# Scan phase: the two masked-product stages merged into one on half-height operands, with the block-diagonal copies removed

A Trainium2 kernel in raw Bass, reviewed for correctness before it was run.

## The reference

~~~python
import jax, jax.numpy as jnp
from jax import lax
import numpy as np
D_MODEL = 2048
BATCH = 1
SEQ = 512
DEPTH = 1
HEAD_DIM = 64
ATTN_GROUPS = ((128, 1), (512, 4), (2048, 16))
N_ATTN_GROUPS = len(ATTN_GROUPS)
ATTN_HEADS_PER_GROUP = 8
ATTN_HEADS = N_ATTN_GROUPS * ATTN_HEADS_PER_GROUP
ATTN_WIDTH = ATTN_HEADS * HEAD_DIM
ATTN_OUT_WIDTH = ATTN_HEADS_PER_GROUP * HEAD_DIM
ALIBI_MAX_BIAS = 8.0
RWKV_HEADS = 16
RWKV_WIDTH = RWKV_HEADS * HEAD_DIM
DECAY_LORA = 64
ICLR_LORA = 64
GATE_LORA = 160
N_DIRS = 2
N_BRANCHES = 2
RWKV_IN_WIDTH = 3 * RWKV_WIDTH + DECAY_LORA + ICLR_LORA + GATE_LORA
IN_WIDTH = 3 * ATTN_WIDTH + RWKV_IN_WIDTH + N_BRANCHES * D_MODEL
FFN_HIDDEN = -(-8 * D_MODEL // (3 * 256)) * 256
RMS_EPS = 1e-6
GN_EPS = 64e-5
L2_EPS = 1e-12
NEG_INF = -1e30
kernel_name = 'hybrid_dilated_attn_rwkv7_swiglu'
def rms_norm(t, w, eps=RMS_EPS):
    tf = t.astype(jnp.float32)
    return tf * lax.rsqrt(jnp.mean(tf * tf, axis=-1, keepdims=True) + eps) * w.astype(jnp.float32)
def dilated_band_attention(q, k, v, dilation, half, slopes):
    b, s, h, e = q.shape
    n = s // dilation
    nb = -(-n // half)
    n_pad = nb * half
    def to_residue(t):
        return t.reshape(b, n, dilation, h, e).transpose(0, 2, 3, 1, 4)
    def band(t):
        tp = jnp.pad(t, ((0, 0), (0, 0), (0, 0), (half, n_pad - n + half), (0, 0)))
        tp = tp.reshape(b, dilation, h, nb + 2, half, e)
        return jnp.concatenate([tp[:, :, :, :-2], tp[:, :, :, 1:-1], tp[:, :, :, 2:]], axis=-2)
    qb = jnp.pad(to_residue(q), ((0, 0), (0, 0), (0, 0), (0, n_pad - n), (0, 0)))
    qb = qb.reshape(b, dilation, h, nb, half, e)
    kb = band(to_residue(k))
    vb = band(to_residue(v))
    q_idx = jnp.arange(nb)[:, None] * half + jnp.arange(half)[None, :]
    k_idx = jnp.arange(nb)[:, None] * half - half + jnp.arange(3 * half)[None, :]
    rel = k_idx[:, None, :] - q_idx[:, :, None]
    valid = (jnp.abs(rel) <= half) & (k_idx[:, None, :] >= 0) & (k_idx[:, None, :] < n)
    dist = (jnp.abs(rel) * dilation).astype(jnp.float32)
    scores = jnp.einsum('bdhnqe,bdhnke->bdhnqk', qb, kb)
    scores = scores - slopes[None, None, :, None, None, None] * dist
    scores = jnp.where(valid, scores, NEG_INF)
    m = jnp.max(scores, axis=-1, keepdims=True)
    p = jnp.exp(scores - m)
    den = jnp.sum(p, axis=-1, keepdims=True)
    out = jnp.einsum('bdhnqk,bdhnke->bdhnqe', p, vb) / den
    lse = (m + jnp.log(den))[..., 0]
    out = out.reshape(b, dilation, h, n_pad, e)[:, :, :, :n].transpose(0, 3, 1, 2, 4).reshape(b, s, h, e)
    lse = lse.reshape(b, dilation, h, n_pad)[:, :, :, :n].transpose(0, 3, 1, 2).reshape(b, s, h)
    return out, lse
def token_shift_centred(z, mu_prev, mu_next):
    z_prev = jnp.pad(z, ((0, 0), (1, 0), (0, 0)))[:, :-1]
    z_next = jnp.pad(z, ((0, 0), (0, 1), (0, 0)))[:, 1:]
    return z + mu_prev * (z_prev - z) + mu_next * (z_next - z)
def dir_stack(fwd, bwd):
    return jnp.stack([fwd, jnp.flip(bwd, axis=1)])
def rwkv7_bidir_scan(r, w, k, v, kk, a):
    def step(state, inp):
        r_t, w_t, k_t, v_t, kk_t, a_t = inp
        sa = jnp.einsum('zbhvk,zbhk->zbhv', state, -kk_t)
        state = (state * w_t[..., None, :] + sa[..., :, None] * (kk_t * a_t)[..., None, :]
                 + v_t[..., :, None] * k_t[..., None, :])
        y = jnp.einsum('zbhvk,zbhk->zbhv', state, r_t)
        return state, y
    xs = tuple(jnp.moveaxis(t, 2, 0) for t in (r, w, k, v, kk, a))
    init = jnp.zeros(r.shape[:2] + (RWKV_HEADS, HEAD_DIM, HEAD_DIM), jnp.float32)
    _, y = lax.scan(step, init, xs)
    return jnp.moveaxis(y, 0, 2)
def to_heads(t):
    return t.reshape(t.shape[:-1] + (RWKV_HEADS, HEAD_DIM))
def setup_inputs(seed: int = 0) -> dict:
    key = jax.random.key(seed)
    ks = jax.random.split(key, 26)
    f32 = jnp.float32
    def nrm(k, shape, scale):
        return jax.random.normal(k, shape, f32) * scale
    L, C = DEPTH, RWKV_WIDTH
    ramp = jnp.linspace(-6.0, -1.0, C, dtype=f32)
    return {
        'x': nrm(ks[0], (BATCH, SEQ, D_MODEL), 1.0),
        'norm1_w': 1.0 + nrm(ks[1], (L, D_MODEL), 0.05),
        'w_in': nrm(ks[2], (L, D_MODEL, IN_WIDTH), D_MODEL ** -0.5),
        'b_gate': nrm(ks[3], (L, N_BRANCHES, D_MODEL), 0.1),
        'q_norm_w': 1.0 + nrm(ks[4], (L, HEAD_DIM), 0.05),
        'k_norm_w': 1.0 + nrm(ks[5], (L, HEAD_DIM), 0.05),
        'shift_mu_prev': jax.random.uniform(ks[6], (L, RWKV_IN_WIDTH), f32, 0.0, 0.5),
        'shift_mu_next': jax.random.uniform(ks[7], (L, RWKV_IN_WIDTH), f32, 0.0, 0.5),
        'decay_w0': ramp + nrm(ks[8], (L, N_DIRS, C), 0.1),
        'decay_w2': nrm(ks[9], (L, N_DIRS, DECAY_LORA, C), 0.5 * DECAY_LORA ** -0.5),
        'iclr_a0': nrm(ks[10], (L, N_DIRS, C), 0.1),
        'iclr_a2': nrm(ks[11], (L, N_DIRS, ICLR_LORA, C), 0.5 * ICLR_LORA ** -0.5),
        'gate_g2': nrm(ks[12], (L, GATE_LORA, C), GATE_LORA ** -0.5),
        'k_k': 0.85 + nrm(ks[13], (L, C), 0.05),
        'k_a': 1.0 + nrm(ks[14], (L, C), 0.05),
        'r_k': nrm(ks[15], (L, RWKV_HEADS, HEAD_DIM), 0.1),
        'ln_x_w': 1.0 + nrm(ks[16], (L, C), 0.05),
        'ln_x_b': nrm(ks[17], (L, C), 0.02),
        'w_branch_attn': nrm(ks[18], (L, ATTN_OUT_WIDTH, D_MODEL), ATTN_OUT_WIDTH ** -0.5),
        'w_branch_rwkv': nrm(ks[19], (L, C, D_MODEL), C ** -0.5),
        'w_out': nrm(ks[20], (L, D_MODEL, D_MODEL), D_MODEL ** -0.5),
        'norm2_w': 1.0 + nrm(ks[21], (L, D_MODEL), 0.05),
        'w_ffn_gate': nrm(ks[22], (L, D_MODEL, FFN_HIDDEN), D_MODEL ** -0.5),
        'w_ffn_up': nrm(ks[23], (L, D_MODEL, FFN_HIDDEN), D_MODEL ** -0.5),
        'w_ffn_down': nrm(ks[24], (L, FFN_HIDDEN, D_MODEL), FFN_HIDDEN ** -0.5),
    }
def reference(x, norm1_w, w_in, b_gate, q_norm_w, k_norm_w, shift_mu_prev, shift_mu_next,
              decay_w0, decay_w2, iclr_a0, iclr_a2, gate_g2, k_k, k_a, r_k, ln_x_w, ln_x_b,
              w_branch_attn, w_branch_rwkv, w_out, norm2_w, w_ffn_gate, w_ffn_up, w_ffn_down):
    f32 = jnp.float32
    b, s, _ = x.shape
    slopes = jnp.exp2(-ALIBI_MAX_BIAS * jnp.arange(1, ATTN_HEADS + 1, dtype=f32) / ATTN_HEADS)
    slopes = slopes.reshape(N_ATTN_GROUPS, ATTN_HEADS_PER_GROUP)
    cuts = np.cumsum([3 * ATTN_WIDTH, RWKV_IN_WIDTH]).tolist()
    rwkv_cuts = np.cumsum([RWKV_WIDTH, RWKV_WIDTH, RWKV_WIDTH, DECAY_LORA, ICLR_LORA]).tolist()
    for layer in range(DEPTH):
        h_in = rms_norm(x, norm1_w[layer]).astype(x.dtype)
        z = h_in @ w_in[layer]
        z_attn, z_rwkv, z_gate = jnp.split(z, cuts, axis=-1)
        qkv = z_attn.astype(f32).reshape(b, s, 3, N_ATTN_GROUPS, ATTN_HEADS_PER_GROUP, HEAD_DIM)
        q = rms_norm(qkv[:, :, 0], q_norm_w[layer]) * HEAD_DIM ** -0.5
        kq = rms_norm(qkv[:, :, 1], k_norm_w[layer])
        va = qkv[:, :, 2]
        outs, lses = [], []
        for g, (window, dilation) in enumerate(ATTN_GROUPS):
            o_g, lse_g = dilated_band_attention(q[:, :, g], kq[:, :, g], va[:, :, g],
                                                dilation, window // (2 * dilation), slopes[g])
            outs.append(o_g)
            lses.append(lse_g)
        alpha = jax.nn.softmax(jnp.stack(lses), axis=0)
        o_attn = jnp.sum(alpha[..., None] * jnp.stack(outs), axis=0).reshape(b, s, ATTN_OUT_WIDTH)
        zr = token_shift_centred(z_rwkv.astype(f32), shift_mu_prev[layer], shift_mu_next[layer])
        r, k_raw, v_raw, w_lo, a_lo, g_lo = jnp.split(zr, rwkv_cuts, axis=-1)
        w_log = -jax.nn.softplus(-(decay_w0[layer][:, None, None, :]
                                   + jnp.einsum('bsr,zrc->zbsc', jnp.tanh(w_lo), decay_w2[layer]))) - 0.5
        decay = jnp.exp(-jnp.exp(w_log))
        iclr = jax.nn.sigmoid(iclr_a0[layer][:, None, None, :]
                              + jnp.einsum('bsr,zrc->zbsc', a_lo, iclr_a2[layer]))
        gate = jax.nn.sigmoid(g_lo) @ gate_g2[layer]
        kk = to_heads(k_raw * k_k[layer])
        kk = kk / jnp.maximum(jnp.sqrt(jnp.sum(kk * kk, axis=-1, keepdims=True)), L2_EPS)
        k_dir = to_heads(k_raw[None] * (1.0 + (iclr - 1.0) * k_a[layer]))
        r_h, v_h = to_heads(r), to_heads(v_raw)
        decay_h, iclr_h = to_heads(decay), to_heads(iclr)
        wkv = rwkv7_bidir_scan(dir_stack(r_h, r_h), dir_stack(decay_h[0], decay_h[1]),
                               dir_stack(k_dir[0], k_dir[1]), dir_stack(v_h, v_h),
                               dir_stack(kk, kk), dir_stack(iclr_h[0], iclr_h[1]))
        wkv = wkv[0] + jnp.flip(wkv[1], axis=1)
        mu = jnp.mean(wkv, axis=-1, keepdims=True)
        var = jnp.mean(jnp.square(wkv - mu), axis=-1, keepdims=True)
        gn = ((wkv - mu) * lax.rsqrt(var + GN_EPS)).reshape(b, s, RWKV_WIDTH) * ln_x_w[layer] + ln_x_b[layer]
        bonus = jnp.sum(jnp.sum(r_h[None] * k_dir * r_k[layer], axis=-1, keepdims=True) * v_h[None], axis=0)
        o_rwkv = (gn + bonus.reshape(b, s, RWKV_WIDTH)) * gate
        gates = jax.nn.sigmoid(z_gate.astype(f32).reshape(b, s, N_BRANCHES, D_MODEL) + b_gate[layer])
        branch_a = o_attn.astype(x.dtype) @ w_branch_attn[layer]
        branch_b = o_rwkv.astype(x.dtype) @ w_branch_rwkv[layer]
        merged = gates[:, :, 0] * branch_a + gates[:, :, 1] * branch_b
        x = x + merged.astype(x.dtype) @ w_out[layer]
        h2 = rms_norm(x, norm2_w[layer]).astype(x.dtype)
        hid = jax.nn.silu(h2 @ w_ffn_gate[layer]) * (h2 @ w_ffn_up[layer])
        x = x + hid @ w_ffn_down[layer]
    return x
_drawn_inputs = setup_inputs
def setup_inputs(seed=0):
    import zlib
    import numpy as np
    out = dict(_drawn_inputs(seed))
    spreads = {}
    factors = {'b_gate': 4.112,
     'q_norm_w': 8.0,
     'k_norm_w': 8.0,
     'decay_w2': 4.689,
     'iclr_a0': 4.052,
     'k_k': 4.098,
     'k_a': 2.991,
     'ln_x_w': 3.573,
     'ln_x_b': 8.0}
    for name, (base, spread) in spreads.items():
        noise = np.random.default_rng([zlib.crc32(name.encode()), seed]).standard_normal(out[name].shape)
        drawn = base * np.exp(spread * noise) if base else spread * noise
        out[name] = __import__('jax').numpy.asarray(drawn.astype(out[name].dtype))
    for name, factor in factors.items():
        out[name] = (out[name] * factor).astype(out[name].dtype)
    return out
~~~

## The kernel before

This version passed the check below.

Parts that the change does not touch are left out, as marked.

~~~python
from contextlib import ExitStack
import numpy as np
import concourse.bass as bass
from concourse import mybir
F32 = mybir.dt.float32
F32R = mybir.dt.float32r
ALU = mybir.AluOpType
ACT = mybir.ActivationFunctionType
AX = mybir.AxisListType
P = 128
SEQ, D_MODEL = 512, 2048
TT = SEQ // P
KD = D_MODEL // P
HEAD_DIM = 64
ATTN_GROUPS = ((128, 1), (512, 4), (2048, 16))
ATTN_HPG = 8
ATTN_HEADS = 24
ATTN_WIDTH = ATTN_HEADS * HEAD_DIM
RW = 1024
NPAIR = RW // P
DECAY_LORA = ICLR_LORA = 64
GATE_LORA = 160
FFN = 5632
KF = FFN // P
RMS_EPS, GN_EPS, L2_EPS = 1e-6, 64e-5, 1e-12
COL_RKV = 3 * ATTN_WIDTH
COL_LORA = COL_RKV + 3 * RW
COL_G = COL_LORA + DECAY_LORA + ICLR_LORA
COL_GATES = COL_G + GATE_LORA
LORA_COLUMNS = (COL_LORA, COL_G, COL_G + P)
ROW_ATTN, ROW_RKV = 0, 3 * ATTN_WIDTH
ROW_SW = ROW_RKV + 3 * RW
ROW_IC = ROW_SW + 2 * RW
ROW_GATE = ROW_IC + 2 * RW
ROW_MIX = ROW_GATE + RW
ROW_KK = ROW_MIX + 2 * D_MODEL
ROW_BONUS = ROW_KK + RW
ROW_END = ROW_BONUS + RW
CH = 64
NCH = SEQ // CH
NQ = 4
HALF = 32
PARAMS = {}
# ... lines 44 to 50 left out
N_PARAM = _at
N_PARAM_A = PARAMS["w0"][0]
N_PARAM_B = PARAMS["c_self"][0] - N_PARAM_A
ROW_BYTES = 4 * P
class Shared:
    pass
def two_faced(nc, ctx, name, shape):
    with nc.sbuf_tensor(name + "_rounded", shape, F32R) as rounded:
        pass
    return rounded, ctx.enter_context(nc.sbuf_tensor(name + "_plain", shape, F32))
def weight_stream(nc, ctx, g, tag=""):
    g.w_raw = [ctx.enter_context(nc.sbuf_tensor(f"w_raw{s}{tag}", [P, KD, P], F32)) for s in range(2)]
    g.w_hi = [ctx.enter_context(nc.sbuf_tensor(f"w_hi{s}{tag}", [P, KD, P], F32R)) for s in range(2)]
    g.w_lo = [ctx.enter_context(nc.sbuf_tensor(f"w_lo{s}{tag}", [P, KD, P], F32R)) for s in range(2)]
    g.w_landed = [nc.alloc_semaphore(f"w_landed{s}{tag}") for s in range(2)]
    g.w_hi_ready = nc.alloc_semaphore(f"w_hi_ready{tag}")
    g.w_lo_ready = nc.alloc_semaphore(f"w_lo_ready{tag}")
    g.w_used = nc.alloc_semaphore(f"w_used{tag}")
    g.out_ready = nc.alloc_semaphore(f"out_ready{tag}")
    g.out_stored = [nc.alloc_semaphore(f"out_stored{s}{tag}") for s in range(2)]
# ... lines 71 to 87 left out
def split_hi(act, g, n, k, dmas=None):
    act.wait_ge(g.w_landed[n.slot], n.slot_count() if dmas is None else dmas)
    if n.c >= 2:
        act.wait_ge(g.w_used, n.count(2))
    act.copy(g.w_hi[n.slot][:, 0:k, :], g.w_raw[n.slot][:, 0:k, :]).then_inc(g.w_hi_ready, 1)
def split_lo(pool, g, n, k):
# ... lines 94 to 96 left out
    pool.tensor_tensor(g.w_lo[n.slot][:, 0:k, :], g.w_raw[n.slot][:, 0:k, :],
                       g.w_hi[n.slot][:, 0:k, :].bitcast(F32), ALU.subtract).then_inc(g.w_lo_ready, 1)
def products(pe, g, n, ks, bank, hi, lo, start=True, stop=True):
    ins = None
    for j, (kw, ka) in enumerate(ks):
# ... lines 102 to 128 left out
def attention_consts(pool, g, consts):
# ... lines 130 to 133 left out
    for j, (off, dil) in enumerate(((0, 1), (-64, 1), (-P, 1), (0, 4))):
        n = 2 * P if j < 3 else P
        pool.iota(g.dist[:, j, 0:n], base=off * dil, pattern=[[dil, n]], channel_multiplier=-dil,
                  allow_small_or_imprecise_dtypes=True).then_inc(consts, 1)
    pool.iota(g.dist[:, 4, 0:P], base=0, pattern=[[16, P]], channel_multiplier=-16,
              allow_small_or_imprecise_dtypes=True).then_inc(consts, 1)
    for gr in range(3):
        for h in range(ATTN_HPG):
            v = -2.0 ** (-8.0 * (gr * ATTN_HPG + h + 1) / ATTN_HEADS)
            pool.memset(g.slope[:, gr, h:h + 1], v).then_inc(consts, 1)
def attention_windows(pool, g, consts, dist_abs):
    pool.wait_ge(dist_abs, 2)
    pool.wait_ge(consts, 31)
    FAR = 1e33
# ... lines 148 to 160 left out
NUNIT = 2 * 2 * NCH
AHEAD = 4
NSET = AHEAD + 1
DECAY_SCALE = float(np.exp(np.float64(-0.5)))
N_SLAB = 3 * NPAIR
EARLY_GATES = 5
NGATE = 32 - EARLY_GATES
KH = KD // 2
RING = 5
PRE_RAW, PRE_HI, PRE_LO = 4, 3, 2
HS = SEQ // 2
PE_SLOT = (("x1", "u"), ("ab", "v"), ("lx", "u"), ("ak", "v"), ("x3", "u"), ("av", "v"), ("qg", "u"),
           ("bk", "v"), ("yh", "u"), ("akv", "v"), ("ts", "u"))
GATE_SHARE = {"ab": 2, "ak": 2, "av": 3, "bk": 3, "akv": 3, "ts": 3}
DVE_SLOT = (("ab", "v"), ("xadd", "u"), ("ak", "v"), ("decays", "w"), ("qg", "u"), ("operands", "w"), ("state", "u"))
ACT_SLOT = (("x1", "u"), ("wx", "u"), ("ux", "u"), ("at", "v"), ("vt", "v"), ("bt", "v"), ("kt", "v"),
            ("exps", "w"), ("v", "w"), ("st", "u"), ("akv", "v"), ("y", "u"), ("bd", "w"))
SLOTS = range(-AHEAD - 1, NUNIT)
def tiles_before(slot):
    first, last, total = AHEAD + 1, NUNIT - AHEAD, KD * NGATE
    k = slot + first
    if k <= first:
        return KD * max(k, 0)
# ... lines 184 to 187 left out
def tiles_after(slot, name):
    names = list(GATE_SHARE)
    share = sum(GATE_SHARE[x] for x in names[:names.index(name) + 1])
    return tiles_before(slot) + (tiles_before(slot + 1) - tiles_before(slot)) * share // KD
def next_halves(slot):
# ... lines 193 to 196 left out
SOON = 6
def slab_done(slot):
    c, left = slab_end(slot)
    if c >= NGATE or left > tiles_before(slot + 1) - tiles_before(slot):
        return None, False
    return c, left < SOON
def bonus_in(slot):
    b, odd = divmod(slot + AHEAD - 1, 2)
# ... lines 205 to 220 left out
PE_AT, DVE_AT, ACT_AT = (slot_counts(s) for s in (PE_SLOT, DVE_SLOT, ACT_SLOT))
def phase_scan(nc, g, a, zt, yt, nb, yb):
    w_in = a["w_in"].rearrange("l (k p) n -> (l p) k n", p=P)
    with ExitStack() as ctx:
        sb = lambda n, s, d=F32: ctx.enter_context(nc.sbuf_tensor(n, s, d))
        sem = nc.alloc_semaphore
        S2 = range(2)
        bank = [ctx.enter_context(nc.psum_tensor(f"sbank{b}", [P, NQ, P], F32)) for b in range(6)]
        gbank = [ctx.enter_context(nc.psum_tensor(f"gbank{b}", [P, SEQ], F32)) for b in range(2)]
        with ExitStack() as early:
            early.enter_context(nc.sbuf_tensor("before_y", [P, 9 * CH], F32))
            y_early = g.y_early = early.enter_context(nc.sbuf_tensor("y_early", [P, 2 * NQ, SEQ], F32))
        y_loaded = sem("y_loaded")
        ends = sb("g_ends", [P, ROW_BYTES // 2 // (4 * NQ), NQ])
        g_end = [ends[:, i, :] for i in range(NSET + 1)]
        w_lo, w_raw, w_hi = g.ring_lo, g.ring_raw, g.ring_hi
        r_in, k_in, kk_in, sw_in, ic_in, v_in = (sb(n, [P, NQ, CH]) for n in ("r_in", "k_in", "kk_in", "sw_in", "ic_in", "v_in"))
        cum, ex, e_inv, b0 = (sb(n, [P, NQ, CH]) for n in ("cum", "ex", "e_inv", "b0"))
        e_in, e_ex = sw_in, ex
        av, b_bd, k_bd, bk, ak_bd = (sb(n, [P, NQ, P]) for n in ("av", "b_bd", "k_bd", "bk", "ak_bd"))
        n_sb = sb("n_sb", [P, NQ, CH])
        y_sb = sb("y_sb", [P, NQ, CH])
        x1, w_bd, u_bd, qg = (sb(n, [P, NQ, P]) for n in ("x1", "w_bd", "u_bd", "qg"))
        state = [sb(f"state{s}", [P, NQ, P]) for s in S2]
        xar = [sb(f"xar{i}", [P, NQ, 3 * CH]) for i in range(NSET)]
        rb, rk, v_t = ([sb(f"{n}{i}", [P, NQ, P]) for i in range(NSET)] for n in ("rb", "rk", "v_t"))
        low = [sb(f"low{s}", [P, NQ, P]) for s in S2]
        d_bd = [sb(f"d_bd{i}", [P, NQ, P]) for i in range(2)]
        both_blocks = sb("blocks", [2 * HALF, HALF, HALF])
        blocks = [both_blocks[HALF * i:HALF * i + HALF, :, :] for i in range(2)]
# ... lines 251 to 258 left out
        inv_stored = [sem(f"inv_stored{i}") for i in range(2)]
        d_landed = [sem(f"d_landed{i}") for i in range(2)]
        w_landed = [sem(f"gate_w_landed{i}") for i in range(RING)]
        hi_ready, lo_ready, w_used, gate_taken = sem("gate_hi_ready"), sem("gate_lo_ready"), sem("gate_w_used"), sem("gate_taken")
        gate_stored = [sem(f"gate_stored{i}") for i in range(2)]
        b_landed, b_chain, b_summed, b_ready, b_stored = (sem(n) for n in ("b_landed", "b_chain", "b_summed", "b_ready", "b_stored"))
        N_ZERO = 3 + 2 + 2 + 2
        def place(n):
            it, s = divmod(n, 2)
            h, i = divmod(it, NCH)
            return s, h, (i * CH if s == 0 else SEQ - CH - i * CH)
        def ordered(t, s):
            return t[:, :, ::-1] if s else t[:, :, :]
# ... lines 272 to 275 left out
        def bonus_bank(slot):
            c, left = slab_end(slot)
            return gbank[c % 2 if left < SOON else (c + 1) % 2]
        def place_of(h, places):
            return (2 * N_SLOT + h) % places
# ... lines 281 to 283 left out
        def hi_half(h):
            i = place_of(h, RING - 1)
            return w_hi[:, i * KH:(i + 1) * KH, :]
        with nc.Block() as block:
            @block.gpsimd
            def _(pool):
                for t in (b_bd, k_bd, ak_bd, w_bd, u_bd, *d_bd):
                    pool.memset(t[:, :, :], 0.0).then_inc(zeroed, 1)
                for t in low:
                    pool.memset(t[:, :, :], 0.0).then_inc(zeroed, 1)
                for t in v_t:
                    pool.memset(t[:, :, :], 0.0).then_inc(zeroed, 1)
                for it in range(NUNIT // 2):
# ... lines 297 to 314 left out
            def _(sp):
                def load(n):
                    s, h, at = place(n)
                    rows = lambda base: zt[base + h * (NQ * P):base + (h + 1) * (NQ * P), at:at + CH].rearrange("(q p) c -> p q c", p=P)
                    for dst, base in ((sw_in, ROW_SW + s * RW), (kk_in, ROW_KK), (ic_in, ROW_IC + s * RW), (k_in, ROW_RKV + RW),
                                      (r_in, ROW_RKV), (v_in, ROW_RKV + 2 * RW)):
# ... lines 321 to 335 left out
                for slot in SLOTS:
# ... lines 337 to 339 left out
                    if 0 <= v < NUNIT:
                        it, s = divmod(v, 2)
                        sp.wait_ge(taken_dve, DVE_AT["ab", v])
                        sp.dma_start(nb[it % 4, s].rearrange("q p t -> p q t"), n_sb[:, :, :]).then_inc(n_stored, 16)
                        if s == 1:
                            sp.wait_ge(n_stored, 16 * (v + 1))
# ... lines 346 to 362 left out
                    if slot % 2 and 0 <= slot + 1 < NUNIT:
# ... lines 364 to 367 left out
                        for s in S2:
                            n = 2 * it + s
                            if n >= 2:
                                sp.wait_ge(made, PE_AT["x3", n - 2])
                            else:
                                sp.wait_ge(zeroed, N_ZERO)
                            for hb in range(2):
                                src = yb[it % 2, 8 * (2 * hb + s):8 * (2 * hb + s) + 8, :].rearrange("(q e) (i t) -> e i q t", e=2, t=HALF)
                                for e in range(2):
                                    at = CH * e + HALF * hb
                                    sp.dma_start(d_bd[s][at:at + HALF, :, at:at + HALF], src[e]).then_inc(d_landed[s], 16)
                            for e in range(2):
                                at = CH * e
# ... lines 381 to 384 left out
                    if 0 <= w < NUNIT - 1:
                        sp.wait_ge(taken_dve, DVE_AT["operands", w])
                        sp.wait_ge(taken_act, ACT_AT["v", w])
                        load(w + 1)
                    if 0 <= u < NUNIT:
                        s, h, at = place(u)
                        sp.wait_ge(taken_act, ACT_AT["y", u])
                        sp.dma_start(yt[s, h * NQ * P:(h + 1) * NQ * P, at:at + CH].rearrange("(q p) c -> p q c", p=P),
                                     y_sb[:, :, :]).then_inc(y_stored, 16)
                    if u == NUNIT - AHEAD:
                        sp.wait_ge(made, PE_AT["bk", NUNIT - 1])
                        sp.wait_ge(y_stored, 16 * (u + 1))
                        for z in S2:
# ... lines 398 to 406 left out
            def _(act):
# ... lines 408 to 423 left out
                def take_gate(c):
# ... lines 425 to 427 left out
                    act.copy(gate[c % 2][:, :], gbank[c % 2][:, :]).then_inc(gate_taken, 1)
                act.wait_ge(zeroed, N_ZERO)
                for slot in SLOTS:
                    c, soon = slab_done(slot - 1)
# ... lines 432 to 434 left out
                    for name, which in ACT_SLOT:
# ... lines 436 to 444 left out
                        if name == "x1":
                            act.wait_ge(made, PE_AT["x1", n])
                            act.copy(x1[:, :, :], bank[0][:, :, :]).then_inc(taken_act, 1)
                        elif name == "at":
                            act.wait_ge(made, PE_AT["av", n])
                            heads_down(xar[st][:, :, CH:P], bank[4][0:CH, :, :])
                        elif name == "vt":
                            if n == 0:
                                act.wait_ge(zeroed, N_ZERO + NSET)
                            for e in range(2):
                                r = slice(CH * e, CH * e + CH)
                                ins = act.copy(v_t[st][r, :, r], bank[4][CH:P, :, r])
                            ins.then_inc(taken_act, 1)
                        elif name == "bt":
                            act.wait_ge(made, PE_AT["bk", n])
                            heads_down(rb[st][:, :, CH:P], bank[1][0:CH, :, :])
                        elif name == "kt":
                            heads_down(rk[st][:, :, CH:P], bank[1][CH:P, :, :])
                        elif name == "wx":
                            act.wait_ge(made, PE_AT["x3", n])
                            spread(w_bd, bank[0][:, :, CH:P], taken_act)
                        elif name == "ux":
                            spread(u_bd, bank[0][:, :, 0:CH], taken_act)
                        elif name == "exps":
                            act.wait_ge(taken_dve, DVE_AT["decays", n])
                            act.activation(g_end[n % (NSET + 1)], by_scan(cum, s)[:, :, CH - 1], ACT.Exp, scale=-DECAY_SCALE)
                            act.activation(e_in[:, :, :], cum[:, :, :], ACT.Exp, scale=-DECAY_SCALE)
                            act.activation(e_ex[:, :, :], ex[:, :, :], ACT.Exp, scale=-DECAY_SCALE)
                            act.activation(e_inv[:, :, :], cum[:, :, :], ACT.Exp, scale=DECAY_SCALE).then_inc(taken_act, 1)
                        elif name == "v":
                            act.wait_ge(landed, 96 * (n + 1))
                            if n >= 1:
                                act.wait_ge(made, PE_AT["av", n - 1])
                            act.copy(av[:, :, CH:P], ordered(v_in, s)).then_inc(taken_act, 1)
                        elif name == "bd":
                            act.wait_ge(taken_dve, DVE_AT["operands", n])
                            if n >= 1:
                                act.wait_ge(made, PE_AT["ak", n - 1])
                            for e in range(2):
                                r = slice(CH * e, CH * e + CH)
                                act.copy(b_bd[r, :, r], bk[r, :, 0:CH])
                            for e in range(2):
                                r = slice(CH * e, CH * e + CH)
                                ins = act.copy(k_bd[r, :, r], bk[r, :, CH:P])
                            ins.then_inc(taken_act, 1)
                        elif name == "akv":
                            act.wait_ge(made, PE_AT["akv", n])
                            compact(xar[st][:, :, 0:CH], bank[3], taken_act)
                        elif name == "y":
                            act.wait_ge(made, PE_AT["yh", n])
                            if n >= 1:
                                act.wait_ge(y_stored, 16 * n)
                            act.copy(ordered(y_sb, s), bank[0][:, :, 0:CH]).then_inc(taken_act, 1)
                        elif name == "st":
                            act.wait_ge(made, PE_AT["yh", n])
                            spread(w_bd, bank[0][:, :, CH:P], taken_act)
                    for h in next_halves(slot + 1)[:1]:
                        high(h)
                c, soon = slab_done(NUNIT - 1)
                if c is not None and not soon:
                    take_gate(c)
            @block.vector
            def _(dve):
                dve.wait_ge(zeroed, N_ZERO)
                strict = g.order[:, 0:1, :].broadcast_to([P, NQ, CH])
                within = g.order[:, 1:2, :].broadcast_to([P, NQ, CH])
                eyes = g.eyes[:, :].unsqueeze(1).broadcast_to([P, NQ, CH])
                def low_part(h, q):
                    if q == 0 and h >= PRE_HI:
                        dve.wait_ge(hi_ready, h + 1 - PRE_HI)
                    r = slice(q * (KH // 2), (q + 1) * (KH // 2))
                    ins = dve.tensor_tensor(raw_half(w_lo, h)[:, r, :], raw_half(w_raw, h)[:, r, :], hi_half(h)[:, r, :].bitcast(F32), ALU.subtract)
                    if q == 1:
# ... lines 518 to 536 left out
                for slot in SLOTS:
# ... lines 538 to 541 left out
                    for name, which in DVE_SLOT:
# ... lines 543 to 546 left out
                        if name == "state":
                            for h in second:
                                low_part(h, 0)
                        if name == "decays" and b is not None and slab_end(slot)[1] >= SOON:
                            bonus_out(b)
                        if not has_stage(name, n):
                            continue
                        s, st = n % 2, n % NSET
                        h = n // (2 * NCH)
                        if name == "ab":
                            dve.wait_ge(made, PE_AT["ab", n])
                            if n >= 1:
                                dve.wait_ge(n_stored, 16 * n)
                            dve.tensor_tensor(n_sb[:, :, :], bank[1][:, :, 0:CH], strict, ALU.mult)
                            dve.tensor_tensor(rb[st][:, :, 0:CH], bank[1][:, :, CH:P], within, ALU.mult).then_inc(taken_dve, 1)
                        elif name == "xadd":
                            dve.wait_ge(made, PE_AT["lx", n])
                            dve.tensor_tensor(xar[st][:, :, 0:P], xar[st][:, :, 0:P], bank[2][:, :, :], ALU.add).then_inc(taken_dve, 1)
                        elif name == "ak":
                            dve.wait_ge(made, PE_AT["ak", n])
                            for e in range(2):
                                r = slice(CH * e, CH * e + CH)
                                dve.tensor_tensor(ak_bd[r, :, r], bank[3][r, :, 0:CH], strict[r], ALU.mult)
                            dve.tensor_tensor(rk[st][:, :, 0:CH], bank[3][:, :, CH:P], within, ALU.mult).then_inc(taken_dve, 1)
                        elif name == "decays":
                            links = 4 * n
                            dve.wait_ge(landed, 96 * (n + 1))
                            flat = lambda t: t[:, :, :].rearrange("p q c -> p (q c)")
                            sw = flat(sw_in)[:, ::-1] if s else flat(sw_in)
                            dve.tensor_tensor_scan(flat(cum), g.seg[:, :], sw, 0.0, ALU.mult, ALU.add).then_inc(prep_chain, 1)
                            dve.tensor_tensor(b0[:, :, :], kk_in[:, :, :], ic_in[:, :, :], ALU.mult).then_inc(prep_chain, 1)
                            ka = param(g, "k_a", h * NQ, NQ).unsqueeze(2).broadcast_to([P, NQ, CH])
                            dve.wait_ge(prep_chain, links + 2)
                            dve.tensor_tensor(flat(ex), flat(cum), sw, ALU.subtract).then_inc(taken_dve, 1)
# ... lines 581 to 583 left out
                            dve.scalar_tensor_tensor(out=k_in[:, :, :], in0=ic_in[:, :, :], scalar=1.0, in1=k_in[:, :, :],
                                                     op0=ALU.add, op1=ALU.mult).then_inc(prep_chain, 1)
                        elif name == "qg":
                            dve.wait_ge(made, PE_AT["qg", n])
                            dve.tensor_tensor(qg[:, :, 0:CH], xar[st][:, :, P:3 * CH], bank[2][:, :, 0:CH], ALU.add)
                            dve.tensor_tensor(qg[:, :, CH:P], eyes, bank[2][:, :, CH:P], ALU.add).then_inc(taken_dve, 1)
                        elif name == "operands":
                            dve.wait_ge(taken_act, ACT_AT["exps", n])
                            dve.wait_ge(prep_chain, 4 * n + 4)
                            if n >= 1:
                                dve.wait_ge(made, PE_AT["bk", n - 1])
                            if n >= NSET:
                                dve.wait_ge(taken_dve, DVE_AT["qg", n - NSET])
                            t = xar[st]
                            dve.scalar_tensor_tensor(out=t[:, :, CH:P], in0=ordered(kk_in, s), scalar=-1.0, in1=by_scan(e_ex, s),
                                                     op0=ALU.mult, op1=ALU.mult).then_inc(prep_ready, 1)
# ... lines 600 to 602 left out
                            dve.wait_ge(prep_ready, n + 1)
                            dve.tensor_copy(av[:, :, 0:CH], t[:, :, CH:P]).then_inc(taken_dve, 1)
                        elif name == "state":
                            dve.wait_ge(made, PE_AT["ts", n])
                            ge = g_end[n % (NSET + 1)].unsqueeze(2).broadcast_to([P, NQ, P])
                            dve.tensor_tensor(state[s][:, :, :], bank[5][:, :, :], ge, ALU.mult).then_inc(taken_dve, 1)
# ... lines 609 to 615 left out
            def _(pe):
                Q = range(NQ)
# ... lines 618 to 633 left out
                def stage(name, n, s, st):
                    if name == "x1":
                        pe.wait_ge(d_landed[s], 96 * (n // 2 + 1))
                        pe.wait_ge(taken_act, ACT_AT["akv", n])
                        if n >= 1:
                            pe.wait_ge(taken_act, ACT_AT["y", n - 1])
                        for q in Q:
                            ins = pe.matmul(bank[0][:, q, :], d_bd[s][:, q, :], xar[st][:, q, 0:P], start=True, stop=True)
                    elif name == "ab":
                        pe.wait_ge(taken_act, ACT_AT["bd", n])
                        for q in Q:
                            ins = pe.matmul(bank[1][:, q, :], b_bd[:, q, :], xar[st][:, q, CH:3 * CH], start=True, stop=True)
                    elif name == "lx":
                        pe.wait_ge(taken_act, ACT_AT["x1", n])
                        if n >= 1:
                            pe.wait_ge(taken_dve, DVE_AT["qg", n - 1])
                        for q in Q:
                            ins = pe.matmul(bank[2][:, q, :], low[s][:, q, :], x1[:, q, :], start=True, stop=True)
                    elif name == "ak":
                        if n >= 1:
                            pe.wait_ge(taken_act, ACT_AT["akv", n - 1])
                        for q in Q:
                            ins = pe.matmul(bank[3][:, q, :], k_bd[:, q, :], xar[st][:, q, CH:3 * CH], start=True, stop=True)
                    elif name == "x3":
                        pe.wait_ge(taken_dve, DVE_AT["xadd", n])
                        for q in Q:
                            ins = pe.matmul(bank[0][:, q, :], d_bd[s][:, q, :], xar[st][:, q, 0:P], start=True, stop=True)
                    elif name == "av":
                        pe.wait_ge(taken_act, ACT_AT["v", n])
                        if n >= 1:
                            pe.wait_ge(taken_act, ACT_AT["vt", n - 1])
                        for q in Q:
                            ins = pe.transpose(bank[4][:, q, :], av[:, q, :], g.ident[:, :])
                    elif name == "qg":
                        pe.wait_ge(taken_act, ACT_AT["wx", n])
                        for q in Q:
                            ins = pe.matmul(bank[2][:, q, :], w_bd[:, q, :], rb[st][:, q, :], start=True, stop=True)
                    elif name == "bk":
                        pe.wait_ge(taken_dve, DVE_AT["ab", n])
                        for q in Q:
                            ins = pe.transpose(bank[1][:, q, :], bk[:, q, :], g.ident[:, :])
                    elif name == "yh":
                        first = (n // 2) % NCH == 0
                        pe.wait_ge(taken_act, ACT_AT["ux", n])
                        pe.wait_ge(taken_dve, DVE_AT["qg", n])
                        if not first:
                            pe.wait_ge(taken_dve, DVE_AT["state", n - 2])
                        for q in Q:
                            o = bank[0][:, q, :]
                            pe.matmul(o, v_t[st][:, q, :], rk[st][:, q, :], start=True, stop=False)
                            ins = pe.matmul(o, u_bd[:, q, :], rb[st][:, q, :], start=False, stop=first)
                            if not first:
                                ins = pe.matmul(o, state[s][:, q, :], qg[:, q, :], start=False, stop=True)
                    elif name == "akv":
                        pe.wait_ge(taken_dve, DVE_AT["ak", n])
                        pe.wait_ge(taken_act, ACT_AT["vt", n])
                        for q in Q:
                            ins = pe.matmul(bank[3][:, q, :], ak_bd[:, q, :], v_t[st][:, q, :], start=True, stop=True)
                    elif name == "ts":
                        pe.wait_ge(taken_act, ACT_AT["st", n])
                        before = [x for x in (n - 1, n - 2, n - 3) if has_stage("state", x)]
                        if before:
                            pe.wait_ge(taken_dve, DVE_AT["state", before[0]])
                        for q in Q:
                            ins = pe.transpose(bank[5][:, q, :], w_bd[:, q, :], g.ident[:, :])
                    ins.then_inc(made, 1)
                bonuses = [0, 0]
                def sum_bonus(b, slot, taken):
                    pe.wait_ge(b_chain, 4 * b + 4)
                    pe.wait_ge(gate_taken, min(taken, NGATE))
                    pe.matmul(bonus_bank(slot)[:, 0:HS], g.head_ones[:, :], b_in[:, 0, :], start=True, stop=True).then_inc(b_summed, 1)
                for slot in SLOTS:
                    at, b = tiles_before(slot), bonus_in(slot)
                    c, left = slab_end(slot)
                    for name, which in PE_SLOT:
                        n = unit_at(slot, which)
                        if has_stage(name, n):
                            stage(name, n, n % 2, n % NSET)
                        if name == "akv" and b is not None and left < SOON:
                            sum_bonus(b, slot, c + 1)
                            bonuses[c % 2] = b + 1
                        if name in GATE_SHARE:
                            for at in range(at, tiles_after(slot, name)):
                                gate_tile(at, bonuses)
                            at = tiles_after(slot, name)
                        if name == "ak" and b is not None and left >= SOON:
                            sum_bonus(b, slot, c)
                            bonuses[(c + 1) % 2] = b + 1
def rsqrt_newton(eng_wait, dve, y, t, s):
    eng_wait(dve.reciprocal(y, y))
    eng_wait(dve.tensor_tensor(t, y, y, ALU.mult))
    eng_wait(dve.tensor_tensor(t, t, s, ALU.mult))
# ... lines 726 to 731 left out
N_SLOT = G0 + EARLY_GATES
ATT_PER_PAIR = 6
N_ATT = (ATTN_HPG // 2) * ATT_PER_PAIR
NOUT = 3
N_BC = 12
NORMS = [x for x in range(Q0, G0) if (x - Q0) % 3 == 1 or ((x - Q0) % 3 == 0 and x < A0)]
JOBS_A_SLOT = 4
LORA_JOBS = ([("w", z, p) for z in range(2) for p in range(NPAIR)] + [("a", z, p) for z in range(2) for p in range(NPAIR)]
             + [("g", 0, p) for p in range(NPAIR)])
NLOUT = 4
# ... lines 742 to 846 left out
PE_DONE, DVE_DONE, ACT_DONE = (pro_counts(f) for f in (pro_pe, pro_dve, pro_act))
def phase_project(nc, g, a, zt, oat):
    w_in = a["w_in"].rearrange("l (k p) n -> (l p) k n", p=P)
    NP = ATTN_HPG // 2
    H = ATTN_HPG
    NH = 2 * N_SLOT
    with ExitStack() as ctx:
        sb = lambda n, s, d=F32: ctx.enter_context(nc.sbuf_tensor(n, s, d))
        ps = lambda n, s: ctx.enter_context(nc.psum_tensor(n, s, F32))
# ... lines 856 to 859 left out
        with ExitStack() as early:
            eb = lambda n, s, d=F32: early.enter_context(nc.sbuf_tensor(n, s, d))
            lout = eb("lout", [P, NLOUT, SEQ])
            rows_a, rows_b = eb("rows_a", [P, P]), eb("rows_b", [P, P])
            with nc.sbuf_tensor("x_tok", [P, TT, D_MODEL], F32) as x_tok:
# ... lines 865 to 1486 left out
BT = 4
NBLK = KF // BT
NPART = KF
RSLOT = 4
MULTS = ("a12b21", "a11b11", "s1t1", "s2t2", "s3t3", "s4b22", "a22t4")
SUMS = ("t1", "t2", "t3", "t4")
FIRST_PART = 4
CHAIN_BEFORE = {"a12b21": None, "a11b11": None, "s1t1": "a12b21", "s2t2": "a11b11", "s3t3": "s2t2", "s4b22": "s1t1", "a22t4": "s3t3"}
FRESH = ("a12b21", "a11b11", "s1t1")
IN_Y = ("a12b21", "s1t1", "s4b22")
LEFT_OF = {"a11b11": 0, "a22t4": 1, "a12b21": 2, "s1t1": 3, "s2t2": 4, "s3t3": 5, "s4b22": 6}
GOES_TO = {"a12b21": (0, 0), "a11b11": (0, 0), "s1t1": (1, 1), "s2t2": (0, 1), "s3t3": (1, 1), "s4b22": (0, 1), "a22t4": (1, 0)}
# ... lines 1499 to 1518 left out
RIGHT_OF = {"a12b21": "w21", "a11b11": "w11", "s1t1": "t1", "s2t2": "t2", "s3t3": "t3", "s4b22": "w22", "a22t4": "t4"}
def phase_output(nc, g, a, zt, yt, oat, out):
# ... lines 1521 to 1526 left out
    KA, KB = ATTN_HPG * HEAD_DIM // P, RW // P
    SB, SO = KD, 2 * KD
    HT = SEQ // 2
    NCHUNK = 2 * NBLK
    with ExitStack() as ctx:
        sem = nc.alloc_semaphore
        bank = [ctx.enter_context(nc.psum_tensor(f"f_bank{i}", [P, SEQ], F32)) for i in range(8)]
# ... lines 1534 to 1539 left out
        NX = NPAIR
        xin = [plain[:, i, :] for i in range(NX)]
        NP = NPAIR
# ... lines 1543 to 1586 left out
        QA, QB = KD // KA, KD // KB
        FEWER = (KD // QA + KD // QB) // 2 - KD
# ... lines 1589 to 1626 left out
        with nc.Block() as block:
# ... lines 1628 to 1737 left out
            def _(pe):
# ... lines 1739 to 1751 left out
                def mean(p):
                    pe.wait_ge(w_ready, p + 1)
                    if p >= 2:
                        pe.wait_ge(d_ready, p - 1)
                    pe.matmul(bank[4 + p % 2][:, :], g.head_ones[:, :], wkv(p), start=True, stop=True).then_inc(mean_made, 1)
                def variance(p):
                    pe.wait_ge(gsq_ready, p + 1)
# ... lines 1759 to 1777 left out
                for p in range(NP):
                    if p >= 2:
                        pe.wait_ge(gn_chain, p - 1)
                    pe.matmul(bank[4 + p % 2][:, :], from_heads[:, p, :], gy, start=True, stop=True).then_inc(bc_made, 1)
                    branch_slab(7 + p)
                branch_slab(15)
# ... lines 1784 to 2294 left out
def build(nc, a, out):
    g = Shared()
    with ExitStack() as ctx:
        zt = nc.dram_tensor("zt", [ROW_END, SEQ], F32, kind="Internal").ap()
        yt = nc.dram_tensor("yt", [2, RW, SEQ], F32, kind="Internal").ap()
        nb = nc.dram_tensor("nb", [4, 2, NQ, P, CH], F32, kind="Internal").ap()
        yb = nc.dram_tensor("yb", [2, HALF, HALF * HALF], F32, kind="Internal").ap()
        sb = lambda n, s, d=F32: ctx.enter_context(nc.sbuf_tensor(n, s, d))
# ... lines 2303 to 2306 left out
        oat = nc.dram_tensor("oat", [ATTN_HPG * HEAD_DIM // P, P, SEQ], F32, kind="Internal").ap()
        with ExitStack() as c1:
            g.h_hi = c1.enter_context(nc.sbuf_tensor("h_hi", [P, KD, SEQ], F32R))
            g.h_lo = c1.enter_context(nc.sbuf_tensor("h_lo", [P, KD, SEQ], F32R))
            g.ring_lo, g.ring_raw = two_faced(nc, c1, "ring_w", [P, RING * KH, P])
            g.ring_hi = c1.enter_context(nc.sbuf_tensor("ring_w_hi", [P, (RING - 1) * KH, P], F32R))
            g.seg = c1.enter_context(nc.sbuf_tensor("seg", [P, NQ * CH], F32))
            g.order = c1.enter_context(nc.sbuf_tensor("order", [P, 2, CH], F32))
            g.eyes = c1.enter_context(nc.sbuf_tensor("eyes", [P, CH], F32))
            c0 = ctx.enter_context(ExitStack())
            g.dist = c0.enter_context(nc.sbuf_tensor("dist", [P, 5, 2 * P], F32))
            g.sel = c0.enter_context(nc.sbuf_tensor("sel", [ATTN_HPG, ATTN_HPG, HEAD_DIM], F32))
            g.slope = c0.enter_context(nc.sbuf_tensor("slope", [P, ROW_BYTES // 2 // (4 * ATTN_HPG), ATTN_HPG], F32))
# ... lines 2320 to 2333 left out
NAMES = ("x", "norm1_w", "w_in", "b_gate", "q_norm_w", "k_norm_w", "shift_mu_prev", "shift_mu_next", "decay_w0", "decay_w2",
         "iclr_a0", "iclr_a2", "gate_g2", "k_k", "k_a", "r_k", "ln_x_w", "ln_x_b", "w_branch_attn", "w_branch_rwkv", "w_out",
         "norm2_w", "w_ffn_gate", "w_ffn_up", "w_ffn_down")
def kernel(**inputs):
# ... lines 2338 to 2343 left out
    for name in NAMES:
        v = _np.ascontiguousarray(inputs[name])
        arrays[f"in_{name}_dram"] = v
        a[name] = nc.dram_tensor(f"in_{name}_dram", v.shape, _mybir.dt.from_np(v.dtype), kind="ExternalInput").ap()
    out = nc.dram_tensor("out_0_dram", (1, SEQ, D_MODEL), _mybir.dt.float32, kind="ExternalOutput").ap()
# ... lines 2349 to 2352 left out
~~~

## The change

The scan built block-diagonal copies `b_bd` and `k_bd` on the scalar engine so that two full-height matmul stages, "ab" and "ak", could form the per-head products. The new stage "abk" uses the packed `bk` tile directly. For each head it takes the 64 partitions of that head as the contraction, so one matmul gives the b products on rows 0–63 and the k products on rows 64–127. Head 0 goes to bank 1 and head 1 to bank 3. The "bd" stage, two zero fills and two buffers go away, and a filler tensor keeps the later SBUF addresses where they were.

~~~diff
--- before.py
+++ after.py
@@ -168,14 +168,14 @@
 KH = KD // 2
 RING = 5
 PRE_RAW, PRE_HI, PRE_LO = 4, 3, 2
 HS = SEQ // 2
-PE_SLOT = (("x1", "u"), ("ab", "v"), ("lx", "u"), ("ak", "v"), ("x3", "u"), ("av", "v"), ("qg", "u"),
+PE_SLOT = (("x1", "u"), ("abk", "v"), ("lx", "u"), ("x3", "u"), ("av", "v"), ("qg", "u"),
            ("bk", "v"), ("yh", "u"), ("akv", "v"), ("ts", "u"))
-GATE_SHARE = {"ab": 2, "ak": 2, "av": 3, "bk": 3, "akv": 3, "ts": 3}
+GATE_SHARE = {"abk": 2, "lx": 2, "av": 3, "bk": 3, "akv": 3, "ts": 3}
 DVE_SLOT = (("ab", "v"), ("xadd", "u"), ("ak", "v"), ("decays", "w"), ("qg", "u"), ("operands", "w"), ("state", "u"))
 ACT_SLOT = (("x1", "u"), ("wx", "u"), ("ux", "u"), ("at", "v"), ("vt", "v"), ("bt", "v"), ("kt", "v"),
-            ("exps", "w"), ("v", "w"), ("st", "u"), ("akv", "v"), ("y", "u"), ("bd", "w"))
+            ("exps", "w"), ("v", "w"), ("st", "u"), ("akv", "v"), ("y", "u"))
 SLOTS = range(-AHEAD - 1, NUNIT)
 def tiles_before(slot):
     first, last, total = AHEAD + 1, NUNIT - AHEAD, KD * NGATE
     k = slot + first
@@ -236,9 +236,10 @@
         w_lo, w_raw, w_hi = g.ring_lo, g.ring_raw, g.ring_hi
         r_in, k_in, kk_in, sw_in, ic_in, v_in = (sb(n, [P, NQ, CH]) for n in ("r_in", "k_in", "kk_in", "sw_in", "ic_in", "v_in"))
         cum, ex, e_inv, b0 = (sb(n, [P, NQ, CH]) for n in ("cum", "ex", "e_inv", "b0"))
         e_in, e_ex = sw_in, ex
-        av, b_bd, k_bd, bk, ak_bd = (sb(n, [P, NQ, P]) for n in ("av", "b_bd", "k_bd", "bk", "ak_bd"))
+        av, bk, ak_bd = (sb(n, [P, NQ, P]) for n in ("av", "bk", "ak_bd"))
+        sb("rest_of_y_early", [P, 2 * NQ, P])
         n_sb = sb("n_sb", [P, NQ, CH])
         y_sb = sb("y_sb", [P, NQ, CH])
         x1, w_bd, u_bd, qg = (sb(n, [P, NQ, P]) for n in ("x1", "w_bd", "u_bd", "qg"))
         state = [sb(f"state{s}", [P, NQ, P]) for s in S2]
@@ -261,9 +262,9 @@
         w_landed = [sem(f"gate_w_landed{i}") for i in range(RING)]
         hi_ready, lo_ready, w_used, gate_taken = sem("gate_hi_ready"), sem("gate_lo_ready"), sem("gate_w_used"), sem("gate_taken")
         gate_stored = [sem(f"gate_stored{i}") for i in range(2)]
         b_landed, b_chain, b_summed, b_ready, b_stored = (sem(n) for n in ("b_landed", "b_chain", "b_summed", "b_ready", "b_stored"))
-        N_ZERO = 3 + 2 + 2 + 2
+        N_ZERO = 1 + 2 + 2 + 2
         def place(n):
             it, s = divmod(n, 2)
             h, i = divmod(it, NCH)
             return s, h, (i * CH if s == 0 else SEQ - CH - i * CH)
@@ -286,9 +287,9 @@
             return w_hi[:, i * KH:(i + 1) * KH, :]
         with nc.Block() as block:
             @block.gpsimd
             def _(pool):
-                for t in (b_bd, k_bd, ak_bd, w_bd, u_bd, *d_bd):
+                for t in (ak_bd, w_bd, u_bd, *d_bd):
                     pool.memset(t[:, :, :], 0.0).then_inc(zeroed, 1)
                 for t in low:
                     pool.memset(t[:, :, :], 0.0).then_inc(zeroed, 1)
                 for t in v_t:
@@ -475,19 +476,8 @@
                             act.wait_ge(landed, 96 * (n + 1))
                             if n >= 1:
                                 act.wait_ge(made, PE_AT["av", n - 1])
                             act.copy(av[:, :, CH:P], ordered(v_in, s)).then_inc(taken_act, 1)
-                        elif name == "bd":
-                            act.wait_ge(taken_dve, DVE_AT["operands", n])
-                            if n >= 1:
-                                act.wait_ge(made, PE_AT["ak", n - 1])
-                            for e in range(2):
-                                r = slice(CH * e, CH * e + CH)
-                                act.copy(b_bd[r, :, r], bk[r, :, 0:CH])
-                            for e in range(2):
-                                r = slice(CH * e, CH * e + CH)
-                                ins = act.copy(k_bd[r, :, r], bk[r, :, CH:P])
-                            ins.then_inc(taken_act, 1)
                         elif name == "akv":
                             act.wait_ge(made, PE_AT["akv", n])
                             compact(xar[st][:, :, 0:CH], bank[3], taken_act)
                         elif name == "y":
@@ -553,22 +543,29 @@
                             continue
                         s, st = n % 2, n % NSET
                         h = n // (2 * NCH)
                         if name == "ab":
-                            dve.wait_ge(made, PE_AT["ab", n])
+                            dve.wait_ge(made, PE_AT["abk", n])
                             if n >= 1:
                                 dve.wait_ge(n_stored, 16 * n)
-                            dve.tensor_tensor(n_sb[:, :, :], bank[1][:, :, 0:CH], strict, ALU.mult)
-                            dve.tensor_tensor(rb[st][:, :, 0:CH], bank[1][:, :, CH:P], within, ALU.mult).then_inc(taken_dve, 1)
+                            for e in range(2):
+                                r = slice(CH * e, CH * e + CH)
+                                dve.tensor_tensor(n_sb[r, :, :], bank[1 + 2 * e][0:CH, :, 0:CH], strict[0:CH], ALU.mult)
+                            for e in range(2):
+                                r = slice(CH * e, CH * e + CH)
+                                ins = dve.tensor_tensor(rb[st][r, :, 0:CH], bank[1 + 2 * e][0:CH, :, CH:P], within[0:CH], ALU.mult)
+                            ins.then_inc(taken_dve, 1)
                         elif name == "xadd":
                             dve.wait_ge(made, PE_AT["lx", n])
                             dve.tensor_tensor(xar[st][:, :, 0:P], xar[st][:, :, 0:P], bank[2][:, :, :], ALU.add).then_inc(taken_dve, 1)
                         elif name == "ak":
-                            dve.wait_ge(made, PE_AT["ak", n])
                             for e in range(2):
                                 r = slice(CH * e, CH * e + CH)
-                                dve.tensor_tensor(ak_bd[r, :, r], bank[3][r, :, 0:CH], strict[r], ALU.mult)
-                            dve.tensor_tensor(rk[st][:, :, 0:CH], bank[3][:, :, CH:P], within, ALU.mult).then_inc(taken_dve, 1)
+                                dve.tensor_tensor(ak_bd[r, :, r], bank[1 + 2 * e][CH:P, :, 0:CH], strict[CH:P], ALU.mult)
+                            for e in range(2):
+                                r = slice(CH * e, CH * e + CH)
+                                ins = dve.tensor_tensor(rk[st][r, :, 0:CH], bank[1 + 2 * e][CH:P, :, CH:P], within[CH:P], ALU.mult)
+                            ins.then_inc(taken_dve, 1)
                         elif name == "decays":
                             links = 4 * n
                             dve.wait_ge(landed, 96 * (n + 1))
                             flat = lambda t: t[:, :, :].rearrange("p q c -> p (q c)")
@@ -638,23 +635,22 @@
                         if n >= 1:
                             pe.wait_ge(taken_act, ACT_AT["y", n - 1])
                         for q in Q:
                             ins = pe.matmul(bank[0][:, q, :], d_bd[s][:, q, :], xar[st][:, q, 0:P], start=True, stop=True)
-                    elif name == "ab":
-                        pe.wait_ge(taken_act, ACT_AT["bd", n])
+                    elif name == "abk":
+                        pe.wait_ge(taken_dve, DVE_AT["operands", n])
+                        if n >= 1:
+                            pe.wait_ge(taken_act, ACT_AT["akv", n - 1])
                         for q in Q:
-                            ins = pe.matmul(bank[1][:, q, :], b_bd[:, q, :], xar[st][:, q, CH:3 * CH], start=True, stop=True)
+                            for e in range(2):
+                                r = slice(CH * e, CH * e + CH)
+                                ins = pe.matmul(bank[1 + 2 * e][:, q, :], bk[r, q, :], xar[st][r, q, CH:3 * CH], start=True, stop=True)
                     elif name == "lx":
                         pe.wait_ge(taken_act, ACT_AT["x1", n])
                         if n >= 1:
                             pe.wait_ge(taken_dve, DVE_AT["qg", n - 1])
                         for q in Q:
                             ins = pe.matmul(bank[2][:, q, :], low[s][:, q, :], x1[:, q, :], start=True, stop=True)
-                    elif name == "ak":
-                        if n >= 1:
-                            pe.wait_ge(taken_act, ACT_AT["akv", n - 1])
-                        for q in Q:
-                            ins = pe.matmul(bank[3][:, q, :], k_bd[:, q, :], xar[st][:, q, CH:3 * CH], start=True, stop=True)
                     elif name == "x3":
                         pe.wait_ge(taken_dve, DVE_AT["xadd", n])
                         for q in Q:
                             ins = pe.matmul(bank[0][:, q, :], d_bd[s][:, q, :], xar[st][:, q, 0:P], start=True, stop=True)
@@ -668,9 +664,9 @@
                         pe.wait_ge(taken_act, ACT_AT["wx", n])
                         for q in Q:
                             ins = pe.matmul(bank[2][:, q, :], w_bd[:, q, :], rb[st][:, q, :], start=True, stop=True)
                     elif name == "bk":
-                        pe.wait_ge(taken_dve, DVE_AT["ab", n])
+                        pe.wait_ge(taken_dve, DVE_AT["ak", n])
                         for q in Q:
                             ins = pe.transpose(bank[1][:, q, :], bk[:, q, :], g.ident[:, :])
                     elif name == "yh":
                         first = (n // 2) % NCH == 0
@@ -715,9 +711,9 @@
                         if name in GATE_SHARE:
                             for at in range(at, tiles_after(slot, name)):
                                 gate_tile(at, bonuses)
                             at = tiles_after(slot, name)
-                        if name == "ak" and b is not None and left >= SOON:
+                        if name == "lx" and b is not None and left >= SOON:
                             sum_bonus(b, slot, c)
                             bonuses[(c + 1) % 2] = b + 1
 def rsqrt_newton(eng_wait, dve, y, t, s):
     eng_wait(dve.reciprocal(y, y))
~~~

## The check

The check is the build for the chip, then a run in the instruction-level simulator with its race detector on. The run must end, and the outputs must be finite and agree with the reference within bounds. The ways it can end:

A. it passes
B. a data race: two accesses to the same memory (SBUF, PSUM or DRAM) that nothing orders, a PSUM bank conflict among them
C. a semaphore race: a wait that different increments can meet, or an increment or clear that is not ordered with a wait and can change what the wait sees
D. deadlock or hang: instructions wait on each other for ever, whether the build finds the cycle, the simulator stops, or the run times out
E. NaN or inf turns up in an output or on the way
F. wrong values: finite, but they differ from the reference by more than the check allows
G. a read of memory that was never written or still holds another tile's data, or an access out of bounds
H. the build refuses the kernel: no space, an operand or instruction that the hardware rules do not allow, or a check of the builder such as low-precision accumulation
I. the chip stops the program with an error

## The review, before the run

Notation: in slot s the stages work on u = s, v = s+4 and w = s+5. This is consistent with `SLOTS` starting at `-AHEAD - 1` and with `NSET` = 5.

**Algebra and shapes.** The old rows `r` of bank 1 held `bk[r,:,0:CH]`ᵀ · `xar[r]`, and bank 3 held the k half. The new `bank[1 + 2 * e]` holds b on 0:64 and k on 64:128 for head e. The four DVE groups read exactly those halves and write the same destinations. `strict[0:CH]` and `strict[CH:P]` replace row-wise masks. That is right if the mask repeats every 64 rows, which the old code already needed for two identical heads. All slices are [64, 4, 64]. Each DVE operation has one PSUM and one SBUF input with equal start partitions.

**Row tiles.** Both operands start at partition 0 or 64. The two row tiles write different banks, so they cannot collide in one bank. Every group is a single start/stop matmul over 128 output rows.

**Bank 1.** ACT "bt" and "kt" of n-1 read it last. The old order came through "bd". Now "abk" waits on `ACT_AT["akv", n - 1]`, and in `ACT_SLOT` "akv" follows "kt" in the same slot, so this is closed. The transpose "bk" overwrites bank 1 and now waits on `DVE_AT["ak", n]`, after all four DVE groups.

**Bank 3.** ACT "akv"(n-1) is waited for directly. PE "akv"(n) waits on DVE "ak"(n), which follows "ab"(n). DVE "ak" lost its own wait, but "ab" before it waits on `PE_AT["abk", n]`.

**bk, av, xar.** "abk" waits on `DVE_AT["operands", n]`, whose increment is on the last instruction of that stage. That wait also covers `av[:, :, 0:CH]` for PE "av", formerly covered through "bd". ACT "at" overwrites `xar[..., CH:P]` only after PE "av", which is later than "abk". `operands` of n waits on PE "bk"(n-1), so `bk` is free.

**Set reuse.** PE "qg" and "yh" of n-5 run in slot n-5, before "abk"(n) in slot n-4, so writing `rb` and `rk` is safe. `ak_bd` is safe because PE "akv"(n-1) also precedes "abk"(n).

**SBUF overlay (the place deserving least trust).** Offsets in bytes per partition: `y_early` spans 2304–18688. Before, `bk` ended exactly at 18688 and `ak_bd` lay outside. Now `av` is 10496–12544, `bk` to 14592, `ak_bd` to 16640 and the filler to 20736. `n_sb` and all later tensors keep their addresses, but `ak_bd` now lies under `y_early`.

The load waits on `PE_AT["bk", NUNIT - 1]`, which precedes "akv"(31), so that wait alone is not enough. At u = 28, however, SP has also waited on `ACT_AT["y", 28]`. ACT waited there on "yh"(28) in slot 28, while "akv"(31) is in slot 27 and had itself waited on DVE "ak"(31). The chain orders the last read and the last write of `ak_bd`.

**Counts.** The memsets are `ak_bd`, `w_bd`, `u_bd`, two `d_bd` and two `low`, which makes 7 = `1 + 2 + 2 + 2`. The later wait for `N_ZERO + NSET` still matches the five `v_t` fills. "abk", "ab" and "ak" each increment once, and the tables are recomputed from the slot lists.

**Deadlock.** "bk" waits on DVE "ak"(v), which sits behind "xadd"(u), which needs PE "lx". "lx" comes earlier in `PE_SLOT`. "abk" needs only slot s-1 work of ACT and DVE. No cycle appears.

**Gate interleave.** Cumulative shares are 2 and 4 as before. The moved `sum_bonus` call still follows the fourth share and precedes "x3", and its bank choice is unchanged.

**Numerics.** Only products with exact zeros were dropped.

Residual doubt: a hidden line keyed on a removed stage name, or a builder rule on fp32 matmuls over 64 rows at partition 64.

A 84%, B 5%, C 1%, D 2%, E 1%, F 2%, G 1%, H 3%, I 1%.

Forecast: A.

## The result

The version passed the check. It also gave the right result on a Trainium2 chip.

## An earlier try

An earlier version of this change failed with a data race:

~~~text
RaceCondition: Single-core race (core 0)
WRITE(y_sb) without proper synchronization with prior op WRITE(y_early) that updates y_loaded to 32, but this WRITE only waited on y_loaded >= 0 since its last clear or decrement (16 increments before that are not counted). The prior op is SDMA packets on HWDGE queue of SP (qSPDynamicHW) engines 0,1,2,3,4,5,6,7,8,9,10,11,12,13,14,15 (#1011 on engine 0).
Prior Instruction I-10704 :  SP DMACopy out=[dt.float32@y_early_set+2048:[[4096, 128], [512, 4], [1, 512]]] in=[dt.float32@yt_set+524288:[[512, 128], [65536, 4], [1, 512]]] queue=qSPDynamicHW mode=Copy oob_is_err=True cce_op=AluOpType.bypass single_packet=False ant_dge_precooked=True  update:S[y_loaded]+=16
Current Instruction I-12018 : ACT TensorCopy wait:S[y_stored]>=464 out=[dt.float32@y_sb_set+63:[[256, 128], [64, 4], [-1, 64]]] in=[dt.float32@sbank0_set:[[512, 128], [128, 4], [1, 64]]]  update:S[scan_taken_act]++1
~~~

From that version to this one:

~~~diff
--- before.py
+++ after.py
@@ -232,18 +232,19 @@
             y_early = g.y_early = early.enter_context(nc.sbuf_tensor("y_early", [P, 2 * NQ, SEQ], F32))
         y_loaded = sem("y_loaded")
         ends = sb("g_ends", [P, ROW_BYTES // 2 // (4 * NQ), NQ])
         g_end = [ends[:, i, :] for i in range(NSET + 1)]
         w_lo, w_raw, w_hi = g.ring_lo, g.ring_raw, g.ring_hi
         r_in, k_in, kk_in, sw_in, ic_in, v_in = (sb(n, [P, NQ, CH]) for n in ("r_in", "k_in", "kk_in", "sw_in", "ic_in", "v_in"))
         cum, ex, e_inv, b0 = (sb(n, [P, NQ, CH]) for n in ("cum", "ex", "e_inv", "b0"))
         e_in, e_ex = sw_in, ex
         av, bk, ak_bd = (sb(n, [P, NQ, P]) for n in ("av", "bk", "ak_bd"))
+        sb("rest_of_y_early", [P, 2 * NQ, P])
         n_sb = sb("n_sb", [P, NQ, CH])
         y_sb = sb("y_sb", [P, NQ, CH])
         x1, w_bd, u_bd, qg = (sb(n, [P, NQ, P]) for n in ("x1", "w_bd", "u_bd", "qg"))
         state = [sb(f"state{s}", [P, NQ, P]) for s in S2]
         xar = [sb(f"xar{i}", [P, NQ, 3 * CH]) for i in range(NSET)]
         rb, rk, v_t = ([sb(f"{n}{i}", [P, NQ, P]) for i in range(NSET)] for n in ("rb", "rk", "v_t"))
         low = [sb(f"low{s}", [P, NQ, P]) for s in S2]
         d_bd = [sb(f"d_bd{i}", [P, NQ, P]) for i in range(2)]
         both_blocks = sb("blocks", [2 * HALF, HALF, HALF])
~~~

## Why

The earlier try decides the riskiest place, the SBUF overlay. Per partition, `before_y` takes 9 · 64 · 4 = 2304 bytes and `y_early` 16384, so `y_early` spans 2304–18688. Its space is then handed out again to the scan's own tensors. `g_ends` takes 256 bytes and ten tensors take 1024 each, so `av` starts at 10496.

Before the change, `av`, `b_bd`, `k_bd` and `bk` ended exactly at 18688, and `n_sb` began at 20736. With two buffers removed and no filler, `n_sb` falls to 16640–17664 and `y_sb` to 17664–18688, both inside `y_early`.

The tool message agrees with these numbers. The second load starts 2048 elements into `y_early`, at byte 10496, and runs to 18688. The lines that issue it are left out; the printed waits and the loop over `S2` place it in the block `if u == NUNIT - AHEAD:`, that is at u = 28, after `sp.wait_ge(y_stored, 16 * (u + 1))`, which asks for 464. ACT's `act.wait_ge(y_stored, 16 * n)` asks for 464 at n = 29. Both can pass together, and the message says that the write had waited only on `y_loaded >= 0`. Units 29 to 31 could still write `y_sb` while the load fills those bytes.

The line `sb("rest_of_y_early", [P, 2 * NQ, P])` takes 4096 bytes, 16640–20736, and puts `n_sb`, `y_sb` and everything after them back. It is the only difference between the two versions shown, so the rest of the change was already in place.

`ak_bd` now lies at 14592–16640, newly under `y_early`. Its last use is PE "akv"(31) in slot 27, since v = slot + 4. The load's wait on `PE_AT["bk", NUNIT - 1]` comes too early in `PE_SLOT` to cover that read. SP also passed `sp.wait_ge(taken_act, ACT_AT["y", u])` at u = 28. ACT "y"(28) waited on PE "yh"(28) in slot 28, and `made` rises in PE order, so "akv"(31) is over.

**Bank 1.** DVE "ab" and "ak" now both read it, and the transpose "bk" overwrites it. Its wait moved to `pe.wait_ge(taken_dve, DVE_AT["ak", n])`. Had it stayed on "ab", the transpose could have overwritten rows 64–127 while "ak" read them (not run). ACT's earlier reads, "bt" and "kt" of n−1, precede "akv" in `ACT_SLOT`, and "abk" waits on `ACT_AT["akv", n - 1]`.

**Bank 3.** The same wait closes ACT's read for n−1. PE "akv"(n) waits on DVE "ak"(n) before it writes.

**Lost waits.** DVE "ak" has no wait of its own, but it follows "ab" on the same queue, and "ab" waits on `PE_AT["abk", n]`. PE "av" used to inherit the "operands" wait through "bd"; it now inherits it from "abk", earlier on PE.

**Counts.** Seven memsets match `1 + 2 + 2 + 2`. With the 3 left in place, the wait for `N_ZERO + NSET` would ask for 14 where the printed fills give 7 + 5 = 12, a hang (not run).

**Values.** Each head's contraction over its own 64 rows drops only products with zeros. The two row tiles of a pair write different banks, `bank[1 + 2 * e]`. The skill page "TensorE: Matmul & The Clock Gate" allows operands that start at partition 0 or 64.

The evidence does not settle which chain satisfied the detector for `ak_bd`. It also does not show whether results are bit-equal to the old ones, or how `g.order` is filled, since those lines are left out.

## On a chip

The version was also run on a Trainium2 chip and gave the right result, so little is left open beyond timings that this run did not meet. The new point for hardware in this change is two row tiles that can be in flight at once. The skill page "PSUM — Partial Sum Buffer" says such tiles raise a collision when they write one bank and quadrant, and the code sends them to banks 1 and 3.

## The review in hindsight

The forecast was right. The step that decided it was the byte count of the overlay: `y_early` to 18688, `ak_bd` now under it, the filler to 20736, and `n_sb` and later tensors at their old addresses. The earlier try failed exactly there, with `y_sb` under `y_early`, which the review's numbers give at once if the filler's 4096 bytes are subtracted.

It also did not accept the load's visible wait on "bk"(31) as enough for `ak_bd`. It looked for a second chain and found it through ACT "y"(28) and PE "yh"(28).

The moved wait of "bk" to DVE "ak", and the inherited waits of DVE "ak" and PE "av", were each closed by a line. The evidence shows no real flaw. The residual doubt about fp32 matmuls over 64 rows at partition 64 is answered by the build, the simulator and the chip run.

## What to carry to other kernels

Where a tensor is laid over addresses that other tensors hold, removing or resizing a buffer can move the ones allocated after it. Recompute the byte ranges and ask, for each tensor that enters the overlay, whether its last use is ordered before the overlay's write. Here two removed buffers would have brought `y_sb` under a load that its writer on ACT did not wait for, had the filler not been added.

When two stages are merged, list what each deleted wait also covered for later instructions. Check that each bank's next writer waits for all of its new readers, on every engine that reads it.
